# A change to a kernel

A Trainium2 kernel in Tile. Each change is traced through the code before it is run; then its result is given, and at the end why.

## The inputs

From the reference program:

~~~python
D_MODEL = 1024
BATCH = 1
SEQ = 512
DEPTH = 1
SSD_EXPAND = 2
SSD_D_INNER = SSD_EXPAND * D_MODEL
SSD_HEAD_DIM = 64
SSD_N_HEADS = SSD_D_INNER // SSD_HEAD_DIM
SSD_N_GROUPS = 4
SSD_HEADS_PER_GROUP = SSD_N_HEADS // SSD_N_GROUPS
SSD_D_STATE = 128
SSD_CONV_WIDTH = 4
SSD_CHUNK = 128
SSD_CONV_DIM = SSD_D_INNER + 2 * SSD_N_GROUPS * SSD_D_STATE
DT_MIN = 1e-3
DT_MAX = 1e-1
SC_WIDTH = D_MODEL
SC_CONV_WIDTH = 3
N_BRANCHES = 2
D_FF = 2816
FFN_CONV_WIDTH = 3
EPS = 1e-6
IN_SPLIT_SIZES = (SSD_D_INNER, SSD_CONV_DIM, SSD_N_HEADS,
                  SC_WIDTH, SC_WIDTH, SC_WIDTH, N_BRANCHES * D_MODEL)
D_IN_PROJ = sum(IN_SPLIT_SIZES)
HEAD_DIM = 64
MIX_WIDTH = D_MODEL
FOURIER_WIDTH = MIX_WIDTH // 2
ATTN_WIDTH = MIX_WIDTH - FOURIER_WIDTH
N_FOURIER_GROUPS = FOURIER_WIDTH // HEAD_DIM
N_SLOTS = ATTN_WIDTH // HEAD_DIM
DILATED_CONFIGS = ((128, 1), (512, 4), (2048, 16))
N_CFG = len(DILATED_CONFIGS)
N_ATTN_HEADS = N_SLOTS * N_CFG
NORM_EPS = 1e-6
def setup_inputs(seed=0):
    out = dict(first_inputs(seed))
    for name, value in second_inputs(seed + 1).items():
        if name != "x":
            out[name + "_2"] = value
    return out
def setup_inputs(seed=0):
    import zlib
    import numpy as np
    out = dict(_drawn_inputs(seed))
    spreads = {}
    factors = {'mix_post_g': 3.247,
     'ssd_conv_b': 8.0,
     'ssd_d': 4.335,
     'ssd_norm_g': 5.893,
     'ffn_pre_g': 2.853,
     'ffn_post_g': 3.795,
     'ffn_conv_b': 6.899,
     'norm_w_2': 6.819,
     'q_norm_w_2': 8.0,
     'k_norm_w_2': 8.0}
    for name, (base, spread) in spreads.items():
        noise = np.random.default_rng([zlib.crc32(name.encode()), seed]).standard_normal(out[name].shape)
        drawn = base * np.exp(spread * noise) if base else spread * noise
        out[name] = __import__('jax').numpy.asarray(drawn.astype(out[name].dtype))
    for name, factor in factors.items():
        out[name] = (out[name] * factor).astype(out[name].dtype)
    return out
~~~

## The kernel

This version passes the check below. Parts that the changes do not touch are left out, as marked.

~~~python
from contextlib import ExitStack
import concourse.bass as bass
import concourse.tile as tile
from concourse import mybir
from concourse._compat import with_exitstack
F32 = mybir.dt.float32
F32R = mybir.dt.float32r
I32 = mybir.dt.int32
AF = mybir.ActivationFunctionType
ALU = mybir.AluOpType
AX = mybir.AxisListType
S = 512
D = 1024
EPS = 1e-6
DI = 2048
NH = 32
DFF = 2816
KFF = DFF // 128
O_XBC = 2048
O_DT = 5120
O_SC = 5152
O_GT = 8224
@with_exitstack
def hybrid_fourier_attention_kernel(ctx: ExitStack, tc: tile.TileContext, A: dict, out: bass.AP):
# ... lines 25 to 28 left out
    cst = ctx.enter_context(tc.tile_pool(name="cst", bufs=1))
    wp = ctx.enter_context(tc.tile_pool(name="wp", bufs=2))
    hp = ctx.enter_context(tc.tile_pool(name="hp", bufs=1))
    pp = ctx.enter_context(tc.tile_pool(name="pp", bufs=2, space=bass.MemoryType.PSUM))
    sp = ctx.enter_context(tc.tile_pool(name="sp", bufs=4))
    def psum(tag):
        return pp.tile([128, 512], F32, tag=tag, bufs=4 if tag == "mm" else 2, name=tag)
    def mm(ps, l, r, start, stop):
        nc.tensor.matmul(ps, l, r, start=start, stop=stop)
    def mm3(ps, a, b, start=True, stop=True):
        mm(ps, a[0], b[0], start, False)
        mm(ps, a[0], b[1], False, False)
        mm(ps, a[1], b[0], False, stop)
    def act(o, i, f=AF.Copy, **kw):
        return nc.scalar.activation(out=o, in_=i, func=f, **kw)
    def tt(o, a, b, op):
        return nc.vector.tensor_tensor(out=o, in0=a, in1=b, op=op)
    def ts(o, a, s1, op0, s2=None, op1=None):
        if op1 is None:
            nc.vector.tensor_scalar(out=o, in0=a, scalar1=s1, scalar2=None, op0=op0)
        else:
            nc.vector.tensor_scalar(out=o, in0=a, scalar1=s1, scalar2=s2, op0=op0, op1=op1)
    def stt(o, a, s, b, op0, op1):
        nc.vector.scalar_tensor_tensor(out=o, in0=a, scalar=s, in1=b, op0=op0, op1=op1)
    MUL, ADD, SUB = ALU.mult, ALU.add, ALU.subtract
    ALL = slice(None)
    def split(src, h, l, scale=None):
        if scale is None:
            return act(h, src), tt(l, src, h.bitcast(F32), SUB)
        else:
            act(h, src, scale=scale)
            stt(l, src, scale, h.bitcast(F32), MUL, SUB)
    def cut(p, *ix):
        return tuple(t[ix] for t in p)
    def pair(pool, shape, tag, bufs=1):
        return (pool.tile(shape, F32R, tag=tag + "h", name=tag + "h", bufs=bufs),
                pool.tile(shape, F32R, tag=tag + "l", name=tag + "l", bufs=bufs))
    def rsqrt(v, w):
        t = lambda nm, dt=F32: sp.tile([128, w], dt, tag=f"rs_{nm}{w}", name=nm, bufs=4 if w == 1 else 1)
        y0 = t("y0", I32)
        ts(y0, v.bitcast(I32), -0.5, MUL, float(0x5F3759DF), ADD)
        y = y0.bitcast(F32)
        for last in (False, True):
            a, z, p = t("a"), t("z"), t("p")
            if w == 1:
                stt(z, y, v, y, MUL, MUL)
            else:
                tt(a, y, y, MUL)
                tt(z, a, v, MUL)
            yn = t("y1" if last else "ym")
            if last:
                ts(p, z, -0.5, MUL, 1.5, ADD)
                tt(yn, p, y, MUL)
            else:
                r = t("r")
                ts(p, z, 0.375, MUL, -1.25, ADD)
                tt(r, p, z, MUL)
                stt(yn, r, 1.875, y, ADD, MUL)
            y = yn
        return y
    def rrms(ss, n, w):
        v = sp.tile([128, w], F32, tag=f"rs_v{w}", name="v", bufs=4 if w == 1 else 1)
        ts(v, ss, 1.0 / n, MUL, EPS, ADD)
        return rsqrt(v, w)
    def rrms2(sa, sb):
        t = lambda nm: sp.tile([128, 1], F32, tag=f"rr_{nm}", name=nm)
        e, v, q, y, z, p, r = (t(n) for n in "evqyzpr")
        ts(e, sa, D * EPS, ADD)
        act(q, sb, AF.Sqrt, bias=e)
        tt(v, sb, e, ADD)
        nc.vector.reciprocal(out=y, in_=q)
        stt(z, y, v, y, MUL, MUL)
        ts(p, z, -0.5 * D ** 0.5, MUL, 1.5 * D ** 0.5, ADD)
        tt(r, p, y, MUL)
        return r
    def wraw(w, c0, nc_, k0, nk):
        raw = wp.tile([128, nk, nc_], F32, tag="wr", name="wr")
        nc.sync.dma_start(
            out=raw, in_=w[k0 * 128:(k0 + nk) * 128, c0:c0 + nc_].rearrange("(k p) c -> p k c", p=128))
        return raw
    def wsub(raw):
        sh = [128, raw.shape[1], raw.shape[2]]
        h = wp.tile(sh, F32R, tag="wh", name="wh", bufs=4)
        l = wp.tile(sh, F32R, tag="wl", name="wl", bufs=4)
        split(raw, h, l)
        return (h, l)
    def proj_n(ps, wc, hT, sl=ALL, k0=0):
        nk = wc[0].shape[1]
        for k in range(nk):
            mm3(ps, cut(wc, ALL, k), cut(hT, ALL, k0 + k, sl), k == 0, k == nk - 1)
    def units_n(w, c0, n, hT, fin, k0=0, nk=8, l0=0, tag="mm"):
        box = {}
        per = min(2048 // (nk * 128), n)
        def unit(i):
            if i % per == 0:
                box["raw"] = wraw(w, c0 + i * 128, min(per, n - i) * 128, k0, nk)
            o = (i % per) * 128
            wc = wsub(box["raw"][:, :, o:o + 128])
            ps = psum(tag)
            proj_n(ps, wc, hT, k0=l0)
            fin(i, ps)
        return [lambda i=i: unit(i) for i in range(n)]
    def units_s(w, c0, lhs, fin, first=None, late=None):
        box = {}
        wd = 256 if first else 512
        per = 1024 // wd
        def unit(o, st):
            if st == 0 and o == 0 and first:
                box["w"] = first
            elif st == 0:
                raws = [wraw(w, c0 + o, wd, k0, 2 * per) for k0 in range(0, 8, 2 * per)]
                with after(late):
                    box["w"] = [wsub(r[:, i:i + per]) for r in raws for i in (0, per)]
            ps = psum("mm")
            for k in range(8):
                mm3(ps[:, 0:wd], cut(lhs, ALL, k, slice(st * 128, st * 128 + 128)), cut(box["w"][k // per], ALL, k % per),
                    k == 0, k == 7)
            fin(slice(o, o + wd), st, ps[:, 0:wd])
        return [lambda o=o, st=st: unit(o, st) for o in range(0, 512, wd) for st in range(4)]
    def after(ins):
        stack = ExitStack()
        for i in ins or []:
            stack.enter_context(tc.issue_after(i))
        return stack
    def weave(main, side):
        done = 0
        for i, m in enumerate(main):
            m()
            upto = (i + 1) * len(side) // len(main)
            while done < upto:
                side[done]()
                done += 1
        for f in side[done:]:
            f()
    ident = cst.tile([128, 128], F32, name="ident")
    nc.sync.dma_start(out=ident, in_=A["ident"])
    ones = cst.tile([128, 128], F32, name="ones")
    nc.vector.memset(ones, 1.0)
    NCA, NCB, NCC, NCD = 120, 120, 88, 88
    cols = cst.tile([128, NCA + NCB + NCC + NCD], F32, name="cols")
    def v128(ap):
        return ap.rearrange("(t p) -> t p", p=128)
    def load_cols(parts, c0, n):
        st = sp.tile([128, 128], F32, tag="colst", name="colst", bufs=2)
        r = 0
        for ap, cnt in parts:
            nc.sync.dma_start(out=st[r:r + cnt, :], in_=ap)
            r += cnt
        ps = psum("tr")
        nc.tensor.transpose(ps[:, 0:n], st[0:n, :], ident[0:n, 0:n])
        nc.vector.tensor_copy(cols[:, c0:c0 + n], ps[:, 0:n])
    C_MG, C_AB, C_SCW, C_SG, C_QW, C_KW = 0, 8, 56, 80, 96, 108
    C_CW = NCA
    C_CB = C_CW + 96
    C_FW = NCA + NCB
    C_FW2 = NCA + NCB + NCC
    C_FB = C_FW2 + 44
    def col(i, n=1):
        return cols[:, i:i + n]
    hT = (hp.tile([128, 8, S], F32R, tag="hh", name="hh"), hp.tile([128, 8, S], F32R, tag="hl", name="hl"))
    c_col = cst.tile([128, 8], F32, name="c_col")
    sds = ExitStack()
    sd = sds.enter_context(tc.tile_pool(name="sd", bufs=1))
    start = ExitStack()
    s0 = start.enter_context(tc.tile_pool(name="s0", bufs=1))
    crow = s0.tile([8, 128], F32, name="crow")
    nc.sync.dma_start(out=crow, in_=A["c"].rearrange("o (t p) -> (o t) p", p=128))
    cps = psum("tr")
    nc.tensor.transpose(cps[:, 0:8], crow, ident[0:8, 0:8])
    act(c_col, cps[:, 0:8], AF.Silu)
    xt = []
    for st in range(4):
        t = s0.tile([128, D], F32, tag=f"x{st}", name=f"x{st}")
        nc.sync.dma_start(out=t, in_=x_d[st * 128:(st + 1) * 128, :])
        xt.append(t)
    load_cols(
        [(v128(A["mix_pre_g"][0]), 8), (v128(A["ada_b"][0]), 48),
         (A["sc_conv_w"][0].rearrange("k (t p) -> (k t) p", p=128), 24),
         (v128(A["ssd_norm_g"][0]), 16), (A["q_norm_w_2"].rearrange("(t h) d -> t (h d)", h=2), 12),
         (A["k_norm_w_2"].rearrange("(t h) d -> t (h d)", h=2), 12)], 0, NCA)
    def silu_c(k):
        return c_col[:, k:k + 1]
    for st in range(4):
        sq = s0.tile([128, D], F32, tag="sq", name="sq")
        ss = sp.tile([128, 1], F32, tag="ss", name="ss")
        act(sq, xt[st], AF.Square, accum_out=ss)
        r = rrms(ss, D, 1)
        act(xt[st], xt[st], scale=r)
    sc_segs = [O_SC + D, O_SC + 2 * D, O_SC]
    pss = [psum("mm") for _ in range(4)] + [psum("aux") for _ in range(2)]
    mod = sp.tile([128, 16], F32, tag="mod", name="mod", bufs=1)
    w0 = []
    def mod_k(k):
        raw_a = s0.tile([128, 8, 256], F32, tag="adar", name="adar", bufs=3)
        for i, c0 in ((0, D), (1, 0)):
            nc.sync.dma_start(
                out=raw_a[:, :, i * 128:(i + 1) * 128],
                in_=ada_w[:, c0 + k * 128:c0 + (k + 1) * 128].rearrange("(k p) c -> p k c", p=128))
        raw_w = s0.tile([128, 768], F32, tag="w0r", name="w0r", bufs=3)
        for i, c0 in enumerate(sc_segs):
            nc.sync.dma_start(out=raw_w[:, i * 256:(i + 1) * 256], in_=w_in[k * 128:(k + 1) * 128, c0:c0 + 256])
        pt = psum("tr")
        for st in range(4):
            nc.tensor.transpose(pt[:, st * 128:(st + 1) * 128], xt[st][:, k * 128:(k + 1) * 128], ident)
        acc = s0.tile([128, 256], F32, tag="ada", name="acc0", bufs=2)
        ts(acc, raw_a[:, 0, :], silu_c(0), MUL)
        for j in range(1, 8):
            stt(acc, raw_a[:, j, :], silu_c(j), acc, MUL, ADD)
        ps = psum("tr")
        mm(ps[:, 0:1], acc[:, 0:128], ones[:, 0:1], True, True)
        mm(ps[:, 1:2], acc[:, 128:256], ones[:, 0:1], True, True)
        t1 = sp.tile([128, 1], F32, tag="t1", name="t1")
        ts(t1, ps[:, 0:1], col(C_AB + 8 + k), ADD, 1.0, ADD)
        tt(mod[:, 2 * k:2 * k + 1], t1, col(C_MG + k), MUL)
        tt(mod[:, 2 * k + 1:2 * k + 2], ps[:, 1:2], col(C_AB + k), ADD)
        hf = s0.tile([128, S], F32, tag="hf", name="hf", bufs=2)
        act(hf, pt, AF.Identity, scale=mod[:, 2 * k:2 * k + 1], bias=mod[:, 2 * k + 1:2 * k + 2])
        split(hf, hT[0][:, k, :], hT[1][:, k, :])
        wc = pair(s0, [128, 768], "w0", 3)
        split(raw_w, *wc)
        w0.append(wc)
    def proj_k(k):
        for i, ps in enumerate(pss):
            mm3(ps, cut(w0[k], ALL, slice(i * 128, i * 128 + 128)), cut(hT, ALL, k), k == 0, k == 7)
    mod_k(0)
    for k in range(8):
        if k < 7:
            mod_k(k + 1)
        proj_k(k)
    start.close()
    scs = ExitStack()
    scp = scs.enter_context(tc.tile_pool(name="scp", bufs=2, side="right", reuse_waits="tile"))
    scT = pair(scp, [128, 8, S], "scT")
    load_cols([(A["ssd_conv_w"][0].rearrange("k (t p) -> (k t) p", p=128), 96), (v128(A["ssd_conv_b"][0]), 24)],
              NCA, NCB)
    load_cols([(A["ffn_conv_w"][0, 0:2].rearrange("k (t p) -> (k t) p", p=128), 88)], NCA + NCB, NCC)
    load_cols([(v128(A["ffn_conv_w"][0, 2]), 44), (v128(A["ffn_conv_b"][0]), 44)], NCA + NCB + NCC, NCD)
    wqk = cst.tile([128, 24], F32, name="wqk")
    act(wqk[:, 0:12], col(C_QW, 12), scale=0.125)
    nc.vector.tensor_copy(wqk[:, 12:24], col(C_KW, 12))
    ymix_d = tc.dram_tile([D, S], F32, name="ymix_d")
    gate_d = tc.dram_tile([D, S], F32, name="gate_d")
    mod_d = tc.dram_tile([4, D], F32, name="mod_d")
    arow_d = tc.dram_tile([1, 128 * 128], F32, name="arow_d")
    def sc_tile(j, cs, ph, pb):
        t = scp.tile([128, S], F32, tag="sct", name="sct")
        tt(t, ph, cs, MUL)
        a = scp.tile([128, S], F32, tag="sca", name="sca")
        act(a, t, scale=col(C_SCW + 16 + j))
        stt(a[:, 1:], t[:, :S - 1], col(C_SCW + 8 + j), a[:, 1:], MUL, ADD)
        stt(a[:, 2:], t[:, :S - 2], col(C_SCW + j), a[:, 2:], MUL, ADD)
        tt(a, pb, a, MUL)
        split(a, scT[0][:, j, :], scT[1][:, j, :])
    def sc_evac(pc):
        cs = scp.tile([128, S], F32, tag="cs", name="cs", bufs=3)
        act(cs, pc)
        return cs
# ... lines 286 to 289 left out
    for jp in range(1, 4):
        def fc(i, ps):
            box["c", i] = sc_evac(ps)
        def fh(i, ps):
            box["h", i] = ps
        def fb(i, ps, jp=jp):
            sc_tile(jp * 2 + i, box["c", i], box["h", i], ps)
        main += units_n(w_in, O_SC + D + jp * 256, 2, hT, fc)
        main += units_n(w_in, O_SC + 2 * D + jp * 256, 2, hT, fh)
        main += units_n(w_in, O_SC + jp * 256, 2, hT, fb)
    for jp in range(4):
        def fg(i, ps):
            t2 = scp.tile([128, S], F32, tag="cs", name="t2", bufs=3)
            act(t2, ps, AF.Tanh, scale=0.5)
            box["g", i] = t2
        def fy(i, ps, jp=jp):
            ym = scp.tile([128, S], F32, tag="sct", name="ym")
            stt(ym, box["g", i], 1.0, ps, ADD, MUL)
            r0 = (jp * 2 + i) * 128
            nc.sync.dma_start(out=ymix_d[r0:r0 + 128, :], in_=ym)
        main += units_n(w_in, O_GT + D + jp * 256, 2, hT, fg)
        main += units_n(A["w_sc_out"][0], jp * 256, 2, scT, fy)
    adas = ExitStack()
    adp = adas.enter_context(tc.tile_pool(name="adp", bufs=1, reuse_waits="tile"))
    one_r = adp.tile([128, 1], F32R, name="one_r")
    act(one_r, ones[:, 0:1])
    def ada_row(r, part, half, gain, one):
        c0 = part * D + half * 512
        sl = slice(half * 512, half * 512 + 512)
        acc = adp.tile([128, 512], F32, tag="ada", name="acc1", bufs=2)
        for k0 in (0, 4):
            raw = adp.tile([128, 4, 512], F32, tag="adr", name="adr", bufs=2)
            nc.sync.dma_start(
                out=raw, in_=ada_w[k0 * 128:(k0 + 4) * 128, c0:c0 + 512].rearrange("(k p) c -> p k c", p=128))
            for k in range(4):
                if k0 + k == 0:
                    ts(acc, raw[:, 0, :], silu_c(0), MUL)
                else:
                    stt(acc, raw[:, k, :], silu_c(k0 + k), acc, MUL, ADD)
        row = adp.tile([1, 2, 512], F32, tag="row", name="row")
        nc.sync.dma_start(out=row[:, 0, :], in_=A["ada_b"][:, c0:c0 + 512])
        if gain is not None:
            nc.sync.dma_start(out=row[:, 1, :], in_=gain[:, sl])
        ps = psum("aux")
        parts = pair(adp, [128, 512], "ads")
        split(acc, *parts)
        for i in range(2):
            mm(ps[0:1, :], one_r, parts[i], i == 0, i == 1)
        tt(row[:, 0, :], ps[0:1, :], row[:, 0, :], ADD)
        if gain is not None:
            stt(row[:, 0, :], row[:, 0, :], 1.0 if one else 0.0, row[:, 1, :], ADD, MUL)
        nc.sync.dma_start(out=mod_d[r:r + 1, sl], in_=row[:, 0, :])
    side = []
    for r, (part, gain, one) in enumerate(
            ((2, A["mix_post_g"], False), (3, None, False), (4, A["ffn_pre_g"], True), (5, A["ffn_post_g"], False))):
        for half in range(2):
            side.append(lambda r=r, part=part, half=half, gain=gain, one=one: ada_row(r, part, half, gain, one))
    triu = sd.tile([128, 128], F32, name="triu")
    dbc = sd.tile([128, NH], F32, name="dbc")
    N1 = lambda nm: sd.tile([128, 128], F32, name=nm)
    dt, acs, dcs, eac, cdk = (N1(n) for n in ("dt", "acs", "dcs", "eac", "cdk"))
    def dt_all(i, pdt):
# ... lines 352 to 354 left out
        dtb = dtp.tile([32, 1], F32, name="dtb")
        nc.sync.dma_start(out=dtb, in_=A["ssd_dt_bias"].rearrange("o h -> h o"))
        alog = dtp.tile([128, NH], F32, name="alog")
        nc.sync.dma_start(out=alog, in_=A["ssd_a_log"].broadcast_to([128, NH]))
        dtT = dtp.tile([32, S], F32, name="dtT")
        ts(dtT, pdt[0:32, :], dtb, ADD)
        pt = psum("tr")
        for c in range(4):
            nc.tensor.transpose(pt[:, c * 32:(c + 1) * 32], dtT[:, c * 128:(c + 1) * 128], ident[0:32, 0:32])
        ptv = pt[:, 0:128]
        N2 = lambda nm: dtp.tile([128, 128], F32, name=nm)
        rl, nx, e, den, tq, t2, pl, adt, arow, alast = (
            N2(n) for n in ("rl", "nx", "sp_e", "den", "tq", "tq2", "pl", "adt", "arow", "alast"))
        ts(rl, ptv, 0.0, ALU.max)
        ts(nx, ptv, 0.0, ALU.min)
        stt(nx, nx, 2.0, ptv, MUL, SUB)
        act(e, nx, AF.Exp)
        ts(den, e, 2.0, ADD)
        nc.vector.reciprocal(out=den, in_=den)
        tt(tq, e, den, MUL)
        tt(t2, tq, tq, MUL)
        ts(pl, t2, 1.0 / 17, MUL, 1.0 / 15, ADD)
        for n in (13, 11, 9, 7, 5, 3, 1):
            tt(pl, pl, t2, MUL)
            ts(pl, pl, 1.0 / n, ADD)
        tt(pl, pl, tq, MUL)
        stt(dt, pl, 2.0, rl, MUL, ADD)
        ea = dtp.tile([128, NH], F32, name="ea")
        act(ea, alog, AF.Exp)
        v3 = lambda t: t.rearrange("p (c h) -> p c h", c=4)
        tt(v3(adt), v3(dt), ea.unsqueeze(1).to_broadcast([128, 4, NH]), MUL)
        ts(adt, adt, -1.0, MUL)
        pa = psum("tr")
        mm(pa[:, 0:128], triu, adt, True, True)
        mm(pa[:, 128:256], ones, adt, True, True)
        mm(pa[:, 256:384], adt, triu, True, True)
        nc.vector.tensor_copy(acs, pa[:, 0:128])
        nc.vector.tensor_copy(alast, pa[:, 128:256])
        nc.vector.tensor_copy(arow, pa[:, 256:384])
        nc.sync.dma_start(out=arow_d.rearrange("o (r l) -> (o r) l", l=128), in_=arow)
        tt(dcs, alast, acs, SUB)
        act(dcs, dcs, AF.Exp)
        act(eac, acs, AF.Exp)
        act(cdk, alast, AF.Exp)
    main += units_n(w_in, O_DT, 1, hT, dt_all)
    weave(main[:6], [])
    weave(main[6:-3], side)
# ... lines 402 to 406 left out
    accp = acc_s.enter_context(tc.tile_pool(name="accp", bufs=1, side="right", reuse_waits="tile"))
    yacc = accp.tile([128, 8, S], F32, name="yacc")
    ssd = ExitStack()
    s1 = ssd.enter_context(tc.tile_pool(name="s1", bufs=1, reuse_waits="tile"))
    def hb(t, c, g):
        return t[:, c * 32 + g * 8:c * 32 + g * 8 + 8].unsqueeze(2).to_broadcast([128, 8, 64])
    def h8(t):
        return t.rearrange("p (h d) -> p h d", h=8)
    def conv_silu(ps, t, a):
        act(a, ps, AF.Identity, scale=col(C_CW + 72 + t), bias=col(C_CB + t))
        for j in (1, 2, 3):
            stt(a[:, j:], ps[:, :S - j], col(C_CW + (3 - j) * 24 + t), a[:, j:], MUL, ADD)
        act(a, a, AF.Silu)
        return a
    def transposes(src):
        ps = psum("tr")
        for c in range(4):
            nc.tensor.transpose(ps[:, c * 128:(c + 1) * 128], src[:, c * 128:(c + 1) * 128], ident)
        return ps
    G = [dict() for _ in range(4)]
    def xs_units(g):
        def fin(i, ps):
            if i == 0:
                G[g]["xs"] = s1.tile([128, 4, 512], F32, tag="xs", name="xs", bufs=2)
            a = conv_silu(ps, g * 4 + i, s1.tile([128, S], F32, tag="cv", name="cv", bufs=3))
            act(G[g]["xs"][:, :, i * 128:(i + 1) * 128], transposes(a).rearrange("p (c n) -> p c n", c=4))
        return units_n(w_in, O_XBC + g * 512, 4, hT, fin)
    def bc_units(g):
        def fb(i, ps):
            bT = conv_silu(ps, 16 + g, s1.tile([128, S], F32, tag="bT", name="bT", bufs=2))
            G[g]["B"] = bT
            G[g]["Bn"] = pair(s1, [128, S], "Bn")
            split(transposes(bT), *G[g]["Bn"])
        def fc(i, ps):
            G[g]["C"] = conv_silu(ps, 20 + g, s1.tile([128, S], F32, tag="cT", name="cT", bufs=1))
            G[g]["Cp"] = pair(s1, [128, S], "Cp")
            split(G[g]["C"], *G[g]["Cp"])
        return units_n(w_in, O_XBC + DI + g * 128, 1, hT, fb) + units_n(w_in, O_XBC + DI + 512 + g * 128, 1, hT, fc)
    def z_units(g):
        def fin(sl, st, ps):
            z = s1.tile([128, 512], F32, tag="z", name="z", bufs=5)
            act(z, ps, AF.Silu)
            G[g].setdefault("z", []).append(z)
        return units_s(w_in, g * 512, hT, fin)
    def ssd_steps(g):
        q = G[g]
        st_ = {}
        def scores():
            ps = psum("aux")
            for c in range(4):
                sl = slice(c * 128, (c + 1) * 128)
                mm(ps[:, sl], q["B"][:, sl], q["C"][:, sl], True, True)
            q["scm"] = s1.tile([128, 4, 128], F32, tag="scm", name="scm")
            tt(q["scm"], ps.rearrange("p (c l) -> p c l", c=4), triu.unsqueeze(1).to_broadcast([128, 4, 128]), MUL)
            q["ss"] = sp.tile([128, 4], F32, tag="ss4", name="ss4", bufs=2)
        def prep(c):
            m = s1.tile([128, 8, 128], F32, tag="m", name="m", bufs=2)
            r0 = (c * 32 + g * 8) * 128
            nc.sync.dma_start(out=m.rearrange("p h l -> p (h l)"), in_=arow_d[:, r0:r0 + 1024].broadcast_to([128, 1024]))
            for h in range(8):
                ci = c * 32 + g * 8 + h
                ts(m[:, h, :], m[:, h, :], acs[:, ci:ci + 1], SUB, 0.0, ALU.min)
            act(m, m, AF.Exp)
            tt(m, m, q["scm"][:, c, :].unsqueeze(1).to_broadcast([128, 8, 128]), MUL)
            xd = s1.tile([128, 512], F32, tag="xd", name="xd", bufs=2)
            tt(h8(xd), h8(q["xs"][:, c, :]), hb(dt, c, g), MUL)
            st_[c] = m, xd
        def states(c):
            xdd = s1.tile([128, 512], F32, tag="xdd", name="xdd")
            tt(h8(xdd), h8(st_[c][1]), hb(dcs, c, g), MUL)
            pst = psum("aux")
            xp = pair(s1, [128, 512], "xp")
            split(xdd, *xp)
            mm3(pst, cut(q["Bn"], ALL, slice(c * 128, (c + 1) * 128)), xp)
            new = s1.tile([128, 512], F32, tag="state", name="state", bufs=2)
            if c == 0:
                act(new, pst)
            else:
                tt(h8(new), h8(st_["state"]), hb(cdk, c, g), MUL)
                tt(new, pst, new, ADD)
            st_["new"] = new
            st_["np"] = pair(s1, [128, 512], "np", 2)
            split(new, *st_["np"])
        def out_y(c):
            m, xd = st_[c]
            yd = psum("aux")
            for h in range(8):
                hs = slice(h * 64, h * 64 + 64)
                mm(yd[:, hs], m[:, h, :], xd[:, hs], True, True)
            y = s1.tile([128, 512], F32, tag="y", name="y", bufs=2)
            tt(h8(y), h8(q["xs"][:, c, :]), dbc[:, g * 8:g * 8 + 8].unsqueeze(2).to_broadcast([128, 8, 64]), MUL)
            tt(y, yd, y, ADD)
            if c:
                yo = psum("aux")
                mm3(yo, cut(q["Cp"], ALL, slice(c * 128, (c + 1) * 128)), st_["sp"])
                yt = s1.tile([128, 512], F32, tag="yt", name="yt")
                tt(h8(yt), h8(yo), hb(eac, c, g), MUL)
                tt(y, y, yt, ADD)
            z = q["z"][c]
            tt(z, y, z, MUL)
            act(y, z, AF.Square, accum_out=q["ss"][:, c:c + 1])
            st_["state"], st_["sp"] = st_.get("new"), st_.get("np")
        def norm():
            r = rrms(q["ss"], 512, 4)
            for c in range(4):
                ts(q["z"][c], q["z"][c], r[:, c:c + 1], MUL)
            q["yT"] = pair(accp, [128, 4, S], "yT")
        def out_t(i):
            pt = psum("tr")
            for c in range(4):
                nc.tensor.transpose(pt[:, c * 128:(c + 1) * 128], q["z"][c][:, i * 128:(i + 1) * 128], ident)
            split(pt, q["yT"][0][:, i, :], q["yT"][1][:, i, :], col(C_SG + g * 4 + i))
        steps = [scores, lambda: prep(0)]
        for c in range(4):
            if c < 3:
                steps += [lambda c=c: prep(c + 1), lambda c=c: states(c)]
            steps.append(lambda c=c: out_y(c))
        steps.append(norm)
        steps += [lambda i=i: out_t(i) for i in range(4)]
        return steps
    def so_units(g):
        def fin(n, ps):
            if g == 0:
                act(yacc[:, n, :], ps)
            else:
                tt(yacc[:, n, :], ps, yacc[:, n, :], ADD)
        box = {}
        def unit(n):
            if n % 4 == 0:
                box["raw"] = wraw(A["w_ssd_out"][0], n * 128, 512, g * 4, 4)
            if n % 2 == 0:
                o = (n % 4) * 128
                box["w"] = wsub(box["raw"][:, :, o:o + 256])
            ps = psum("mm")
            for k in range(4):
                mm3(ps, cut(box["w"], ALL, k, slice((n % 2) * 128, (n % 2) * 128 + 128)), cut(G[g]["yT"], ALL, k),
                    k == 0, k == 3)
            fin(n, ps)
        return [lambda n=n: unit(n) for n in range(8)]
    def gate_units(n0, nn):
        def fin(n, ps):
            t1 = s1.tile([128, S], F32, tag="cv", name="t1g", bufs=3)
            act(t1, ps, AF.Tanh, scale=0.5)
            nc.sync.dma_start(out=gate_d[(n0 + n) * 128:(n0 + n + 1) * 128, :], in_=t1)
        return units_n(w_in, O_GT + n0 * 128, nn, hT, fin)
    for f in xs_units(0) + bc_units(0):
        f()
    weave(z_units(0), [])
    for g in range(4):
        main = so_units(g - 1) if g else gate_units(0, 2)
        main = main + (xs_units(g + 1) + bc_units(g + 1) if g < 3 else gate_units(2, 6))
        weave(main, ssd_steps(g))
        if g < 3:
# ... lines 560 to 563 left out
    gr = grs.enter_context(tc.tile_pool(name="gr", bufs=1, reuse_waits="tile"))
    def row_tile(pool, ap, nm):
        t = pool.tile([128, D], F32, tag=nm, name=nm, bufs=1)
        nc.sync.dma_start(out=t, in_=ap.broadcast_to([128, D]))
        return t
    mixs = ExitStack()
    mp = mixs.enter_context(tc.tile_pool(name="mp", bufs=2, reuse_waits="tile"))
    gg1 = row_tile(mp, mod_d[0:1, :], "gg1")
    sh2, a2 = (row_tile(mp, mod_d[i:i + 1, :], nm) for i, nm in ((1, "sh2"), (2, "a2")))
    mixT = pair(mp, [128, 8, S], "mixT")
    f1 = [mp.tile([128, 512], F32, tag=f"f{st}", name=f"f{st}", bufs=1) for st in range(4)]
    po = [psum("mm") for _ in range(4)]
    box = {}
    for n in range(8):
# ... lines 578 to 584 left out
        t1 = mp.tile([128, S], F32, tag="t1", name="t1r")
        nc.sync.dma_start(out=t1, in_=gate_d[n * 128:(n + 1) * 128, :])
        ym = mp.tile([128, S], F32, tag="ym", name="ymr")
        nc.sync.dma_start(out=ym, in_=ymix_d[n * 128:(n + 1) * 128, :])
        py = psum("aux")
# ... lines 590 to 592 left out
        tt(yacc[:, n, :], py, yacc[:, n, :], ADD)
        stt(t1, t1, 1.0, yacc[:, n, :], ADD, MUL)
        tt(t1, t1, ym, ADD)
        split(t1, mixT[0][:, n, :], mixT[1][:, n, :], 0.5)
        for st in range(4):
            mm3(po[st], cut(mixT, ALL, n, slice(st * 128, st * 128 + 128)), cut(box["v"], ALL, n % 2), n == 0, n == 7)
# ... lines 599 to 603 left out
    def new_hT(nm):
        return (hp.tile([128, 8, S], F32R, tag="hh", name=nm + "h"), hp.tile([128, 8, S], F32R, tag="hl", name=nm + "l"))
    def second_half(op, W, k0, lhs, f, part, load, gg, store, a, b, dst, ahead):
        nk = len(lhs)
        pss = [psum("aux" if st < 2 else "mm") for st in range(4)]
        pre, xrs, ends = [], [], []
        for st in range(4):
            xr = op.tile([128, D], F32, tag="xr", name="xr", bufs=3)
            load(xr, st)
            xrs.append(xr)
            ss = op.tile([128, 2], F32, tag=f"ss{st}", name=f"ss{st}")
            q = op.tile([128, 512], F32, tag="q", name="q")
            act(q, f[st], AF.Square, accum_out=ss[:, 0:1])
            tt(f[st], f[st], gg[:, 0:512], MUL)
            pre.append(ss)
        def go(w, st, k):
            mm3(pss[st], cut(lhs[k], ALL, slice(st * 128, st * 128 + 128)), w, k == 0, k == nk - 1)
# ... lines 621 to 631 left out
        for st in range(4):
            for k in range(8):
                go(cut(ws[k // 2], ALL, k % 2), st, lead + k)
            xr, ps, ss = xrs[st], pss[st], pre[st]
            if part is not None:
                tt(part[st], ps, part[st], ADD)
                ps = part[st]
            q = op.tile([128, 512], F32, tag="q", name="q")
            act(q, ps, AF.Square, accum_out=ss[:, 1:2])
            t = op.tile([128, 512], F32, tag="t", name="t")
            tt(t, ps, gg[:, 512:1024], MUL)
            r = rrms2(ss[:, 0:1], ss[:, 1:2])
            s3 = sp.tile([128, 2], F32, tag="s3", name="s3")
            xa = op.tile([128, D], F32, tag="xa", name="xa")
            for h, src in ((0, f[st]), (1, t)):
                sl = slice(h * 512, h * 512 + 512)
                stt(xr[:, sl], src, r, xr[:, sl], MUL, ADD)
                act(q, xr[:, sl], AF.Square, accum_out=s3[:, h:h + 1])
                tt(xa[:, sl], xr[:, sl], a[:, sl], MUL)
            store(xr, st)
            r = rrms2(s3[:, 0:1], s3[:, 1:2])
            sc = slice(st * 128, (st + 1) * 128)
            for h in range(2):
                sl = slice(h * 512, h * 512 + 512)
                if b is None:
                    ts(xa[:, sl], xa[:, sl], r, MUL)
                else:
                    stt(xa[:, sl], xa[:, sl], r, b[:, sl], MUL, ADD)
                pt = psum("tr")
                for k in range(4):
                    c = (h * 4 + k) * 128
                    nc.tensor.transpose(pt[:, k * 128:(k + 1) * 128], xa[:, c:c + 128], ident)
                last = split(pt.rearrange("p (k s) -> p k s", k=4), dst[0][:, h * 4:h * 4 + 4, sc], dst[1][:, h * 4:h * 4 + 4, sc])
            ends.append([i.ins for i in last])
        return ends
    h2T = new_hT("h2")
    fws = ExitStack()
    fw = fws.enter_context(tc.tile_pool(name="fw", bufs=1, side="right", reuse_waits="tile"))
    wcs0 = {}
    w_up, w_down = A["w_up"][0], A["w_down"][0]
    def ffn_ahead():
        for i, c0 in enumerate((0, DFF)):
            raw = wraw(w_up, c0, 256, 0, 8)
            for j in range(2):
                wcs0[i, j] = pair(fw, [128, 8, 128], f"w{i}{j}")
                split(raw[:, :, j * 128:(j + 1) * 128], *wcs0[i, j])
    with tc.tile_pool(name="op1", bufs=1, side="right", reuse_waits="tile") as op:
        ends = second_half(op, A["w_o"][0], 0, [cut(mixT, ALL, k) for k in range(8)], f1, None,
                    lambda t, st: nc.sync.dma_start(out=t, in_=x_d[st * 128:(st + 1) * 128, :]), gg1,
                    lambda t, st: nc.sync.dma_start(out=x1_d[st * 128:(st + 1) * 128, :], in_=t), a2, sh2, h2T, ffn_ahead)
    mixs.close()
    ff = ExitStack()
    fp = ff.enter_context(tc.tile_pool(name="fp", bufs=2, reuse_waits="tile"))
    part = [[fp.tile([128, 512], F32, tag=f"pt{st}{h}", name=f"pt{st}{h}", bufs=1) for st in range(4)] for h in range(2)]
    def conv3(ps, t, nm):
        a = fp.tile([128, S], F32, tag=nm, name=nm)
        act(a, ps, AF.Identity, scale=col(C_FW2 + t), bias=col(C_FB + t))
        stt(a[:, 1:], ps[:, :S - 1], col(C_FW + 44 + t), a[:, 1:], MUL, ADD)
        stt(a[:, 2:], ps[:, :S - 2], col(C_FW + t), a[:, 2:], MUL, ADD)
        return a
    def perm(t):
        return t.rearrange("p (i a b) -> p b a i", a=4, b=4)
    def bai(t):
        return t.rearrange("p (b a i) -> p b a i", a=4, b=4)
# ... lines 696 to 698 left out
    KA = 12
    def ffn_pair(n, pg, pv):
        ga = conv3(pg, n, "ga")
        act(ga, ga, AF.Silu)
        va = conv3(pv, KFF + n, "va")
        tt(ga, ga, va, MUL)
        f = pair(fp, [128, S], "fT", KA)
        act(bai(f[0]), perm(ga))
        tt(bai(f[1]), perm(ga), bai(f[0].bitcast(F32)), SUB)
        fT.append(f)
    for jp in range(KFF // 2):
        order = ((0, 0), (0, 1), (1, 0), (1, 1))
        ps = {}
# ... lines 712 to 723 left out
        for o in order:
            ps[o] = psum("mm")
            with after(ends[3] if jp == 1 else None):
                w = wsub(raws[o[0]][:, :, o[1] * 128:o[1] * 128 + 128])
            proj_n(ps[o], w, h2T)
            if o[0]:
                ffn_pair(jp * 2 + o[1], ps[0, o[1]], ps[o])
        if jp * 2 + 2 == KA:
            for half in range(2):
# ... lines 733 to 742 left out
                for st in range(4):
                    if st % 2:
                        act(part[half][st], pss[st])
                    else:
                        nc.vector.tensor_copy(part[half][st], pss[st])
    pss = [psum("mm") for _ in range(4)]
    for kt in range(KA, KFF, 2):
# ... lines 750 to 760 left out
    def load_x1(t, b):
        v = x1_d.rearrange("(i a b) d -> b a i d", a=4, b=4)
        for a in range(4):
            nc.sync.dma_start(out=t[a * 32:(a + 1) * 32, :], in_=v[b, a])
    qws = ExitStack()
    qw = qws.enter_context(tc.tile_pool(name="qw", bufs=1, side="right", reuse_waits="tile"))
    wq0 = []
    def q_ahead():
        raw = wraw(A["w_in_2"], 1024, 256, 0, 8)
        for j in range(2):
            wq0.append(pair(qw, [128, 4, 256], f"wq{j}"))
            split(raw[:, j * 4:j * 4 + 4], *wq0[j])
    with tc.tile_pool(name="op2", bufs=1, side="right", reuse_waits="tile") as op:
        ends = second_half(op, w_down, KA, fT[KA:], part[0], part[1], load_x1, gg2,
                    lambda t, st: nc.sync.dma_start(out=x2_d[st * 128:(st + 1) * 128, :], in_=t), nw, None, hnT, q_ahead)
    ff.close()
    grs.close()
    w2 = A["w_in_2"]
    a0 = ctx.enter_context(tc.tile_pool(name="a0", bufs=1, reuse_waits="tile"))
    aqs = ExitStack()
    aq = aqs.enter_context(tc.tile_pool(name="aq", bufs=1, reuse_waits="tile"))
    ff32 = a0.tile([128, 4, S], F32, name="ff32")
    stat = [a0.tile([128, 4, 2, 4, 2], F32, name=f"st{c}") for c in range(3)]
    st0 = a0.tile([128, 4, 4, 4], F32, name="st0p")
# ... lines 785 to 788 left out
    def qk_units(c, n, cell):
        nm = "qk"[n]
        def fin(sl, st, ps):
            h0, nh = sl.start // 64, (sl.stop - sl.start) // 64
            if h0 == 0:
                if st == 0:
                    cell["n" + nm] = []
                    cell["s" + nm] = a0.tile([128, 32], F32, tag="ssq", name="ssq", bufs=2)
                cell["n" + nm].append(aq.tile([128, 512], F32, tag="qn", name="qn" + nm, bufs=8))
            act(cell["n" + nm][st][:, sl], ps)
            sq = aq.tile([128, 512], F32, tag="sq", name="sq", bufs=2)
            act(sq[:, sl], ps, AF.Square)
            o = st * 8 + h0
            nc.vector.tensor_reduce(out=cell["s" + nm][:, o:o + nh], in_=sq[:, sl].rearrange("p (h d) -> p h d", h=nh), axis=AX.X, op=ADD)
        kw = dict(first=wq0, late=ends[3]) if c == n == 0 else {}
        return units_s(w2, 1024 + n * 1536 + c * 512, hnT, fin, **kw)
    def qk_steps(c, n, cell):
        nm = "qk"[n]
        def norm():
            r = rrms(cell["s" + nm], 64, 32)
            for st in range(4):
                t = cell["n" + nm][st]
                tt(h8(t), h8(t), r[:, st * 8:st * 8 + 8].unsqueeze(2).to_broadcast([128, 8, 64]), MUL)
            cell[nm] = []
        def tr(p):
            pt = psum("tr")
            for st in range(4):
                nc.tensor.transpose(pt[:, st * 128:(st + 1) * 128], cell["n" + nm][st][:, p * 128:(p + 1) * 128], ident)
            d = aq.tile([128, S], F32, tag=f"{nm}T", name=f"{nm}T", bufs=6)
            w = wqk[:, n * 12 + c * 4 + p:n * 12 + c * 4 + p + 1]
            if c == 0:
                act(perm(d), bai(pt), scale=w)
            else:
                act(d, pt, scale=w)
            cell[nm].append(d)
        return [norm] + [lambda p=p: tr(p) for p in range(4)]
    def v_units(c, cell):
        def fin(sl, st, ps):
            if st == 0:
                if c == 0:
                    cell["vt"] = [aq.tile([128, 512], F32, tag="qn", name="vt", bufs=8) for _ in range(4)]
                else:
                    cell["v"] = av.tile([128, 5, 512], F32, tag="v", name="v", bufs=2)
            act(cell["vt"][st] if c == 0 else cell["v"][:, st, :], ps)
            if c == 0:
# ... lines 834 to 836 left out
                if st == 3:
                    v = cell["v"] = av.tile([128, 5, 512], F32, tag="v", name="v", bufs=2)
# ... lines 839 to 844 left out
    def attn_steps(c, cell):
        W = 256 if c == 0 else 128
        nb = 512 // W
        box = {}
        def bank(p, e, b0):
            h, r0 = 2 * p + e, e * 64
            if b0 == 0 and e == 0:
                box["bias"] = av.tile([128, 2 * W], F32, tag="bias", name="bias", bufs=2)
# ... lines 853 to 856 left out
            P_ = av.tile([128, 512], F32, tag="P", name="P", bufs=4)
# ... lines 858 to 879 left out
        def turn(p, e, b0):
            P_ = box.pop((p, e, b0))
            PT = av.tile([128, 512], F32, tag="PT", name="PT", bufs=2)
# ... lines 883 to 893 left out
        def pv(p, b0):
            v, po = cell["v"], box["po", p]
            PT = [turn(p, e, b0) for e in range(2)]
            n = W // 128
            for j in range(nb):
                b = b0 + j
                for i in range(n):
                    pc = (j * n + i) * 128
                    for e in range(2):
                        h = 2 * p + e
                        mm(po[e * 64:e * 64 + 64, b * 128:b * 128 + 128], v[:, b + i, h * 64:h * 64 + 64],
                           PT[e][:, pc:pc + 128], i == 0, i == n - 1)
        def fin(p):
            o = av.tile([128, 512], F32, tag="o", name="o", bufs=2)
            if c == 0:
                act(bai(o), perm(box["po", p]))
            else:
                act(o, box["po", p])
            if c < 2:
                nc.sync.dma_start(out=o_d[c, p], in_=o)
            else:
                cell["o", p] = o
        def stats(p):
            nc.sync.dma_start(out=s0_d[p].rearrange("(b q) (s e) -> q s b e", b=4, s=2), in_=stat[0][:, p])
            v = s0_d[p].rearrange("(i a b) j -> a i b j", a=4, b=4)
            for a in range(4):
                nc.sync.dma_start(out=st0[a * 32:(a + 1) * 32, p], in_=v[a])
# ... lines 921 to 940 left out
    def weights(p):
        f3 = lambda nm: a0.tile([128, 4, 2], F32, tag=nm, name=nm, bufs=2)
# ... lines 943 to 946 left out
        ws = a0.tile([128, 3, 4, 2], F32, tag="wc", name="wc", bufs=2)
# ... lines 948 to 955 left out
        wn = a0.tile([128, 2, 3, 4], F32, tag="wn", name="wn", bufs=2)
        for c in range(3):
            tt(wn[:, :, c, :].rearrange("p e b -> p b e"), ws[:, c], den, MUL)
        pt = psum("tr")
        nc.tensor.transpose(pt[0:24, 0:128], wn.rearrange("p e c b -> p (e c b)"), ident)
        wr = a0.tile([24, 128], F32, tag="wrow", name="wrow", bufs=2)
        nc.vector.tensor_copy(wr, pt[0:24, 0:128])
        nc.sync.dma_start(out=w_d[p], in_=wr)
        t = wb[p] = av.tile([128, 3, 512], F32, tag="wb", name="wb")
# ... lines 965 to 967 left out
    def combine(p):
        os_ = []
        for c in range(2):
            o = av.tile([128, 512], F32, tag=f"ol{c}", name=f"ol{c}")
# ... lines 972 to 980 left out
        yT2[4 + p] = tuple(aq.tile([128, S], F32R, tag=nm + "T", name="ya" + nm, bufs=6) for nm in "qk")
# ... lines 982 to 984 left out
    fo = fos.enter_context(tc.tile_pool(name="fo", bufs=1, reuse_waits="tile"))
    H = 258
    fbox = {}
    def fourier_tables():
        dft = fo.tile([64, 128], F32, name="dft")
        nc.sync.dma_start(out=dft, in_=A["dft_c"])
        wfo = fo.tile([64, 8, 64], F32, name="wfo")
        nc.sync.dma_start(out=wfo, in_=A["w_fourier_2"].rearrange("g c d -> c g d"))
        tb = fo.tile([128, 2, 2, H], F32, name="tb")
        nc.sync.dma_start(out=tb, in_=A["dft_s"].rearrange("(k p) t h -> p t k h", p=128))
        alt = fo.tile([1, H], F32, name="alt")
        nc.sync.dma_start(out=alt, in_=A["dft_alt"])
        mf = fo.tile([128, 4, 2, 128], F32, name="mf")
        nc.gpsimd.memset(mf, 0.0)
        for t in range(2):
# ... lines 1000 to 1003 left out
            od = fo.tile([64, 4, 64], F32, tag="od", name="od", bufs=2)
# ... lines 1005 to 1007 left out
    def fourier_fold(i, ps):
        un = fo.tile([128, S], F32, tag="un", name="un", bufs=2)
        act(perm(un), bai(ps))
        ue = fo.tile([128, 384], F32, tag="ue", name="ue", bufs=2)
        uo = fo.tile([128, 256], F32, tag="uo", name="uo", bufs=2)
        rev = un[:, 511:256:-1]
        tt(ue[:, 1:256], un[:, 1:256], rev, ADD)
        tt(uo[:, 1:256], un[:, 1:256], rev, SUB)
        nc.gpsimd.memset(uo[:, 0:1], 0.0)
        nc.vector.tensor_copy(ue[:, 0:1], un[:, 0:1])
        nc.vector.tensor_copy(ue[:, 256:384], un[:, 256:384])
        fbox[i] = (ue, uo)
    def fourier_steps(i):
        def ch():
# ... lines 1022 to 1028 left out
            ve = fo.tile([128, 384], F32, tag="ve", name="ve", bufs=1)
            vo = fo.tile([128, 256], F32, tag="vo", name="vo", bufs=1)
# ... lines 1031 to 1033 left out
        def sq():
# ... lines 1035 to 1042 left out
            o = fo.tile([128, H], F32, tag="fo_o", name="fo_o", bufs=1)
# ... lines 1044 to 1058 left out
    av = aqs.enter_context(tc.tile_pool(name="av", bufs=1, reuse_waits="tile"))
    yp = ctx.enter_context(tc.tile_pool(name="yp", bufs=1, side="right", reuse_waits="tile"))
# ... lines 1061 to 1069 left out
    def silu2(o, ps):
        act(o, ps, AF.Tanh, scale=0.5)
        stt(o, o, 1.0, ps, ADD, MUL)
    def fg(i, ps):
        g = yp.tile([128, S], F32, tag="gs", name="gs", bufs=4)
        silu2(g, ps)
        yT2["g", i] = g
    def ff_(i, ps):
        g = yp.tile([128, S], F32, tag="gf", name="gf", bufs=1)
        silu2(g, ps)
        tt(bai(g), bai(g), perm(ff32[:, i, :]), MUL)
        yT2[i] = tuple(aq.tile([128, S], F32R, tag="qn", name="yf", bufs=8) for _ in range(2))
        split(g, *yT2[i], 0.5)
    weave(units_n(w2, 5632, 4, hnT, fg) + units_n(w2, 512, 4, hnT, ff_), attn_steps(2, cells[2]))
    op = ctx.enter_context(tc.tile_pool(name="op3", bufs=1, side="right", reuse_waits="tile"))
    ov = out.rearrange("o (i a b) d -> b a (o i) d", a=4, b=4)
    for half in range(2):
        raws = [wraw(A["w_out_2"], half * 512, 512, k0, 4) for k0 in (0, 4)]
        wcs = [wsub(raws[k // 2][:, (k % 2) * 2:(k % 2) * 2 + 2]) for k in range(4)]
        for st in range(4):
# ... lines 1090 to 1092 left out
            xr = op.tile([128, 512], F32, tag="xo", name="xo", bufs=2)
# ... lines 1094 to 1121 left out
        bias = [np.where(ok, -s * np.abs(rel) * dil, -1e30) for s in slope]
        t[f"bias{c}"] = np.concatenate(bias, 1).astype(np.float32)
    return t
_INS = ["x", "c", "ada_w", "ada_b", "mix_pre_g", "mix_post_g", "w_in", "ssd_conv_w", "ssd_conv_b",
# ... lines 1126 to 1128 left out
def kernel(**inputs):
# ... lines 1130 to 1136 left out
    for name, a in given.items():
        arrays[f"in_{name}_dram"] = a
        args[name] = nc.dram_tensor(f"in_{name}_dram", a.shape, mybir.dt.from_np(a.dtype), kind="ExternalInput").ap()
    o = nc.dram_tensor("out_0_dram", (1, S, D), F32, kind="ExternalOutput").ap()
# ... lines 1141 to 1145 left out
~~~

## The check

Each version is built for the chip and then run in the instruction-level simulator with its race detector on. The run must end, and the outputs must be finite and agree with the reference within bounds. A version can fail by a data race, a semaphore race, a deadlock, NaN or inf, wrong values, a read of memory that it has not written, or a refusal by the build. The simulator fills memory that was never written with NaN and refuses most reads of bytes that still belong to an earlier tile. Tile gives a tile its slot at its first write; tiles of one tag take their slots in the order in which the code first writes them, while other ready work may be reordered; a deadlock over slots is found when the kernel is built.

## Change 1, to the kernel above

~~~diff
--- before.py
+++ after.py
@@ -93,7 +93,10 @@
     def rrms2(sa, sb):
         t = lambda nm: sp.tile([128, 1], F32, tag=f"rr_{nm}", name=nm)
         e, v, q, y, z, p, r = (t(n) for n in "evqyzpr")
-        ts(e, sa, D * EPS, ADD)
+        if sa is None:
+            nc.vector.memset(e, D * EPS)
+        else:
+            ts(e, sa, D * EPS, ADD)
         act(q, sb, AF.Sqrt, bias=e)
         tt(v, sb, e, ADD)
         nc.vector.reciprocal(out=y, in_=q)
@@ -206,13 +209,15 @@
          (A["sc_conv_w"][0].rearrange("k (t p) -> (k t) p", p=128), 24),
          (v128(A["ssd_norm_g"][0]), 16), (A["q_norm_w_2"].rearrange("(t h) d -> t (h d)", h=2), 12),
          (A["k_norm_w_2"].rearrange("(t h) d -> t (h d)", h=2), 12)], 0, NCA)
+    ab1 = sp.tile([128, 8], F32, tag="ab1", name="ab1", bufs=1)
+    ts(ab1, col(C_AB + 8, 8), 1.0, ADD)
     def silu_c(k):
         return c_col[:, k:k + 1]
     for st in range(4):
         sq = s0.tile([128, D], F32, tag="sq", name="sq")
         ss = sp.tile([128, 1], F32, tag="ss", name="ss")
         act(sq, xt[st], AF.Square, accum_out=ss)
-        r = rrms(ss, D, 1)
+        r = rrms2(None, ss)
         act(xt[st], xt[st], scale=r)
     sc_segs = [O_SC + D, O_SC + 2 * D, O_SC]
     pss = [psum("mm") for _ in range(4)] + [psum("aux") for _ in range(2)]
@@ -230,17 +235,27 @@
         pt = psum("tr")
         for st in range(4):
             nc.tensor.transpose(pt[:, st * 128:(st + 1) * 128], xt[st][:, k * 128:(k + 1) * 128], ident)
-        acc = s0.tile([128, 256], F32, tag="ada", name="acc0", bufs=2)
-        ts(acc, raw_a[:, 0, :], silu_c(0), MUL)
-        for j in range(1, 8):
-            stt(acc, raw_a[:, j, :], silu_c(j), acc, MUL, ADD)
+        np_ = 8 if k == 0 else 0
         ps = psum("tr")
-        mm(ps[:, 0:1], acc[:, 0:128], ones[:, 0:1], True, True)
-        mm(ps[:, 1:2], acc[:, 128:256], ones[:, 0:1], True, True)
-        t1 = sp.tile([128, 1], F32, tag="t1", name="t1")
-        ts(t1, ps[:, 0:1], col(C_AB + 8 + k), ADD, 1.0, ADD)
-        tt(mod[:, 2 * k:2 * k + 1], t1, col(C_MG + k), MUL)
-        tt(mod[:, 2 * k + 1:2 * k + 2], ps[:, 1:2], col(C_AB + k), ADD)
+        for i in range(2):
+            for j in range(np_):
+                mm(ps[:, i:i + 1], raw_a[:, j, i * 128:(i + 1) * 128], silu_c(j), j == 0, j == np_ - 1)
+        if np_ == 8:
+            ts(mod[:, 2 * k:2 * k + 1], ps[:, 0:1], ab1[:, k:k + 1], ADD, col(C_MG + k), MUL)
+            tt(mod[:, 2 * k + 1:2 * k + 2], ps[:, 1:2], col(C_AB + k), ADD)
+        else:
+            acc = s0.tile([128, 256], F32, tag="ada", name="acc0", bufs=2)
+            ts(acc, raw_a[:, np_, :], silu_c(np_), MUL)
+            for j in range(np_ + 1, 8):
+                stt(acc, raw_a[:, j, :], silu_c(j), acc, MUL, ADD)
+            for i in range(2):
+                mm(ps[:, 2 + i:3 + i], acc[:, i * 128:(i + 1) * 128], ones[:, 0:1], True, True)
+            two = sp.tile([128, 2], F32, tag="two", name="two")
+            nc.vector.tensor_copy(two, ps[:, 0:2])
+            t1 = sp.tile([128, 1], F32, tag="t1", name="t1")
+            stt(t1, ps[:, 2:3], ab1[:, k:k + 1], two[:, 0:1], ADD, ADD)
+            tt(mod[:, 2 * k:2 * k + 1], t1, col(C_MG + k), MUL)
+            stt(mod[:, 2 * k + 1:2 * k + 2], ps[:, 3:4], col(C_AB + k), two[:, 1:2], ADD, ADD)
         hf = s0.tile([128, S], F32, tag="hf", name="hf", bufs=2)
         act(hf, pt, AF.Identity, scale=mod[:, 2 * k:2 * k + 1], bias=mod[:, 2 * k + 1:2 * k + 2])
         split(hf, hT[0][:, k, :], hT[1][:, k, :])
~~~

### Trace

1. The hunks, in order.
- Hunk 1, `rrms2`: when `sa is None`, tile `e` (pool `sp`, tag `rr_e`, [128, 1], pool default of 4 slots) is filled by a VectorE memset of `D * EPS`.
- Hunk 2a: new tile `ab1` ([128, 8], tag `ab1`, one slot), computed from `col(C_AB + 8, 8)`, that is `cols[:, 16:24]`, plus 1.0.
- Hunk 2b: the input norm calls `rrms2(None, ss)` in place of `rrms(ss, D, 1)`; tags `rr_e` to `rr_r` now get four earlier users.
- Hunk 3, `mod_k`: `np_` is 8 for k = 0 and 0 otherwise. For k = 0, two groups of eight matmuls write `ps[:, 0:1]` and `ps[:, 1:2]` (tag `tr`, 2 slots). For k ≥ 1, the `acc` path writes `ps[:, 2:3]` and `ps[:, 3:4]`, and a new tile `two` ([128, 2]) is copied from `ps[:, 0:2]`.

2. Hunk 1 and 2b, the value. With `sa` None, `e` = 1024 · 1e-6. `act(q, sb, AF.Sqrt, bias=e)` gives q = sqrt(ss + D·EPS), and `tt(v, sb, e, ADD)` gives v = ss + D·EPS. Then y = 1/q, z = y·v·y, p = sqrt(D)·(1.5 − 0.5 z), r = p·y. That is one Newton step on 1/sqrt(v), scaled by 32.
The old call gave 1/sqrt(ss/D + EPS) = sqrt(D)/sqrt(ss + D·EPS). The two expressions are equal. The Trainium skill, page "ScalarE: Activation LUTs", warns that the error budget of sqrt is loose. The Newton step squares the relative error, so even a first guess off by 1e-3 ends near 1e-6.

3. Hunk 1, writes and slots. Is each `rr_` tile written before it is read? `e` by the memset, `q` by the activation, `v`, `y`, `z`, `p`, `r` each by the line above their first reader. `ss` is written by `accum_out=ss`. The loop runs st = 0..3, one tile per tag per trip, four slots per tag. The last reader, `act(xt[st], xt[st], scale=r)`, sits in the same trip, so all four are released long before `second_half` asks for the tags again. The memset targets a float32 SBUF tile, which VectorE may write.

4. Hunk 2a. `cols[:, 16:24]` is written by `nc.vector.tensor_copy(cols[:, c0:c0 + n], ps[:, 0:n])` in the first `load_cols`, with c0 = 0 and n = 120, directly above the new line. Column k of `ab1` is `ada_b` column `C_AB + 8 + k` plus 1, the same sum that the removed `ts(t1, ..., col(C_AB + 8 + k), ADD, 1.0, ADD)` formed. The tile adds 32 bytes per partition.

5. Hunk 3, k = 0, matmuls. `np_` = 8. The stationary operand `raw_a[:, j, i*128:(i+1)*128]` is [128, 128] float32, and the moving operand `silu_c(j)` is `c_col[:, j:j+1]`, [128, 1] float32, written earlier by `act(c_col, cps[:, 0:8], AF.Silu)`. The output column is the sum over partition p and j of ada_w[j·128 + p, c]·silu(c)[j·128 + p], which equals the old `acc` reduced by `ones`. Both halves of `raw_a` are filled by the two DMAs at the top of `mod_k`.
Do the two groups in one bank disturb each other? The loop has i outside and j inside: group 0 (j = 0..7) is issued whole before group 1 starts with `start` true. The Trainium skill, page "PSUM — Partial Sum Buffer", states that matmuls start and complete in program order and that a first matmul clears the written-bits of the bank but leaves the data. Column 0 is final when its bits are cleared, and nothing accumulates onto it later.

6. Hunk 3, k = 0, readers. `ts(mod[:, 0:1], ps[:, 0:1], ab1[:, 0:1], ADD, col(C_MG), MUL)` has one PSUM tensor input and two float32 pointer scalars of one dtype. It yields (scale + b + 1)·g. `tt(mod[:, 1:2], ps[:, 1:2], col(C_AB), ADD)` yields the shift. Both columns read were written by this tile's matmuls, so trip 0 reproduces the old `mod[:, 0:2]`.

7. Hunk 3, k = 1. `np_` = 0. `ps = psum("tr")` makes a new tile. The inner loop `for j in range(np_)` has zero trips, so no matmul writes `ps[:, 0:1]` or `ps[:, 1:2]`. The `else` branch builds `acc` from j = 0 and j = 1..7, the full sum. The two matmuls write `ps[:, 2:3]` (i = 0) and `ps[:, 3:4]` (i = 1), bytes 8 to 15 of each partition.
The next line is `nc.vector.tensor_copy(two, ps[:, 0:2])`, which reads bytes 0 to 7. Who writes those bytes under this tile? No printed line does: the only writers of this `ps` are the two matmuls into columns 2 and 3. A `start` matmul clears bits, not data, so it does not zero columns 0 and 1 either.

8. What the bytes hold. Tag `tr` has two slots. Its tiles in code order are `cps`, the `ps` of `load_cols`, `pt` of k = 0, `ps` of k = 0, `pt` of k = 1, `ps` of k = 1. When `ps` of k = 1 takes its slot, `pt` of k = 1 is still live, because its reader `act(hf, pt, ...)` needs `mod[:, 2:4]`, which depends on this `ps`. The free slot is therefore the other one, used earlier by a `tr` tile. Every earlier tile of the tag wrote columns 0 and 1: `cps[:, 0:8]`, `ps[:, 0:120]`, `pt[:, 0:128]`, and `ps[:, 0:2]` of k = 0. The bytes read belong to an earlier tile, and the simulator refuses such a read. Were it allowed, `two` would add stale values into `t1` and `mod`, but the refusal comes first.

9. Trips k = 4 and k = 7 take the same branch, with `np_` = 0, and repeat the read of columns 0 and 1. The first to run is k = 1, called as `mod_k(k + 1)` in the first loop trip.

10. Remaining places. `stt(t1, ps[:, 2:3], ab1[:, k:k+1], two[:, 0:1], ADD, ADD)` and the last `stt` each take one PSUM tensor, one SBUF tensor and one SBUF scalar, all starting at partition 0. Is there a slot cycle on `tr`? Each trip holds `pt` and `ps` together, two tiles on two slots; `ps` of trip k is released by its VectorE readers and `pt` by `act(hf, ...)`, neither of which waits on trip k + 1. The copy into `two` needs the tile's slot, which the matmuls into columns 2 and 3 obtain. Tags `two` (4 slots), `t1` and `ada` (2 slots, now seven tiles) are consumed within their trip. Tile generates the semaphores, and the diff adds none by hand.

11. Weighing. The norm, `ab1` and trip 0 hold up, and no operand or space total points to a refusal by the build. One fault is certain on every schedule: for k = 1 to 7, `nc.vector.tensor_copy(two, ps[:, 0:2])` reads PSUM columns that this tile never wrote. NaN or wrong values would only follow from that read and rank behind it. The run is expected to stop in `mod_k(1)` on a read of bytes still holding an earlier `tr` tile's data.

Verdict before the run: it reads memory that it has not written, or goes out of bounds (chance of passing: 2 in 100).

### Result

The version read memory that it had not written, or went out of bounds.

~~~text
RuntimeError: Attempt to read data for psum tensor tr_239 (id: 12) accessed memory that's potentially conflicting with
  - tr_195 (line 35, id: 9)
~~~

## Trying a fix

Step 7 found this fault, and step 8 the conflict: `tr_239` fits the `ps` of trip k = 1, read by the copy into `two`, and `tr_195`, made at line 35 in `psum`, an earlier tile. With no partial sum, columns 2 and 3 must feed `mod` directly.

~~~diff
--- before.py
+++ after.py
@@ -251,10 +251,6 @@
             for i in range(2):
                 mm(ps[:, 2 + i:3 + i], acc[:, i * 128:(i + 1) * 128], ones[:, 0:1], True, True)
-            two = sp.tile([128, 2], F32, tag="two", name="two")
-            nc.vector.tensor_copy(two, ps[:, 0:2])
-            t1 = sp.tile([128, 1], F32, tag="t1", name="t1")
-            stt(t1, ps[:, 2:3], ab1[:, k:k + 1], two[:, 0:1], ADD, ADD)
-            tt(mod[:, 2 * k:2 * k + 1], t1, col(C_MG + k), MUL)
-            stt(mod[:, 2 * k + 1:2 * k + 2], ps[:, 3:4], col(C_AB + k), two[:, 1:2], ADD, ADD)
+            ts(mod[:, 2 * k:2 * k + 1], ps[:, 2:3], ab1[:, k:k + 1], ADD, col(C_MG + k), MUL)
+            tt(mod[:, 2 * k + 1:2 * k + 2], ps[:, 3:4], col(C_AB + k), ADD)
         hf = s0.tile([128, S], F32, tag="hf", name="hf", bufs=2)
         act(hf, pt, AF.Identity, scale=mod[:, 2 * k:2 * k + 1], bias=mod[:, 2 * k + 1:2 * k + 2])
~~~

Trips 1 to 7 now read only columns 2 and 3, which their two matmuls write, and `acc` already holds the full sum, so scale and shift are complete. Both forms match those of trip 0, and `two` and `t1` leave pool `sp`, so space only shrinks. The remaining risk is what the stopped run hid: the one-step root in `rrms2(None, ss)` and the changed rounding of trip 0, both expected to be small against the bounds. Chance of passing: 93 in 100.

The patched version passed the check.

The run confirms that the read was the fault: the version passes, though not run on a chip. The patch cures it and adds no order; one run of its single hunk does not prove the changed lines separately. It gives up the join of the two paths: under an `np_` from 1 to 7, columns 0 and 1 would be dropped silently. "must feed `mod` directly" is too strong: a memset of `two` to 0 in place of the copy, when `np_` is 0, would also do.

## Why change 1 failed

The rule is the check's, and the message shows it for this read: most reads of bytes that still belong to an earlier tile are refused. Before the change both columns read, `ps[:, 0:1]` and `ps[:, 1:2]`, had their own matmul in every trip.

A chip would be harmed (not run). The Trainium skill, page "PSUM — Partial Sum Buffer", states that a first matmul clears bits and leaves unwritten bytes with their old data, so stale values would be added into `mod`.

The trace in hindsight. Step 7 decided it, with step 8 for the earlier owner of the bytes and step 9 for the first such read.

Two slips, without effect. Step 3 says that `v` is written "by the line above" its first reader. The first reader of `v`, `stt(z, y, v, y, MUL, MUL)`, stands two lines below the write, after the reciprocal. Step 4 calls `ab1` "the same sum" that the removed `ts(t1, ...)` formed and speaks of `ada_b` column `C_AB + 8 + k`. The removed line also added `ps[:, 0:1]`, and the index is a column of `cols`; `ab1` holds only the bias plus 1.

Step 8 left the earlier owner open. Counting PSUM tiles from 1 (`cps`, the `ps` of `load_cols`, six `pss`), id 9 is likely `pt` of k = 0. The first run reached the simulator, so the build accepted the operands and found no slot cycle. The patched version passed, so the check found no second fault in the lines that the patch kept.

To carry over. When a count such as `np_` splits work between two paths and can be 0, run the zero case by hand and check that every column read afterwards, of a tile in PSUM or in SBUF, has a writer under that same tile.
